# A change to a kernel

A Trainium2 kernel in Tile. Each change is traced through the code before it is run; then its result is given, and at the end why.

## The inputs

From the reference program:

~~~python
D_MODEL = 1024
BATCH = 1
SEQ = 512
DEPTH = 2
GRID_W = 64
CTX_LEN = 256
N_BRANCH = 4
BRANCH_W = 512
HY_CH = 512
HY_ORDER = 2
HY_BANDS = 16
HY_EMB = 1 + 2 * HY_BANDS
HY_FFN = 64
HY_MIN_DECAY = 3.07
HY_MAX_DECAY = 15.35
GA_HEADS = 4
GA_KV = 2
GA_HD = 128
ML_HEADS = 4
ML_HD = 128
ML_CHUNK = 64
ML_GATES = 2 * 2 * ML_HEADS
WA_HEADS = 8
WA_KV = 2
WA_HD = 64
WINDOW = 128
Q_BLOCK = 128
ROPE_BASE = 10000.0
D_FF = 4 * D_MODEL
EPS = 1e-6
NEG_INF = -1e30
HY_COLS = 3 * HY_CH
GA_COLS = (GA_HEADS + 2 * GA_KV) * GA_HD
ML_COLS = 4 * ML_HEADS * ML_HD + ML_GATES
WA_COLS = (WA_HEADS + 2 * WA_KV) * WA_HD
GATE_COLS = N_BRANCH * D_MODEL
N_IN = HY_COLS + GA_COLS + ML_COLS + WA_COLS + GATE_COLS
kernel_name = "hybrid_parallel_gated_diffusion_block"
_first_inputs = setup_inputs
_narrow_inputs = setup_inputs
~~~

The reference program's inputs, by name, type and shape:

~~~text
x: float32 [1, 512, 1024]
c: float32 [1, 1024]
ctx: float32 [1, 256, 1024]
c_ctx: float32 [1024]
w_mod: float32 [2, 1024, 6144]
b_mod: float32 [2, 6144]
ln1_g: float32 [2, 1024]
ln2_g: float32 [2, 1024]
w_in: float32 [2, 1024, 9488]
hy_conv_w: float32 [2, 3, 1536]
hy_conv_b: float32 [2, 1536]
hy_pe_w1: float32 [2, 33, 64]
hy_pe_b1: float32 [2, 64]
hy_freq: float32 [2, 2, 64]
hy_pe_w2: float32 [2, 64, 64]
hy_pe_b2: float32 [2, 64]
hy_pe_w3: float32 [2, 64, 2048]
hy_decay: float32 [2, 2048]
hy_skip: float32 [2, 2, 512]
ga_q_g: float32 [2, 128]
ga_k_g: float32 [2, 128]
ml_conv_w: float32 [2, 3, 1024]
ml_conv_b: float32 [2, 1024]
ml_gate_b: float32 [2, 16]
ml_norm_g: float32 [2, 512]
wa_sink: float32 [2, 8]
w_up: float32 [2, 4, 512, 1024]
w_out: float32 [2, 1024, 1024]
mlp_w1: float32 [2, 1024, 4096]
mlp_b1: float32 [2, 4096]
mlp_w2: float32 [2, 4096, 1024]
mlp_b2: float32 [2, 1024]
final_g: float32 [1024]
~~~

## The kernel

This version passes the check below. Parts that the changes do not touch are left out, as marked.

~~~python
import itertools
import math
from collections import deque
from contextlib import ExitStack
import numpy as np
import concourse.bass as bass
import concourse.tile as tile
from concourse import mybir
from concourse._compat import with_exitstack
F32 = mybir.dt.float32
F32R = mybir.dt.float32r
I32 = mybir.dt.int32
AF = mybir.ActivationFunctionType
ALU = mybir.AluOpType
AX = mybir.AxisListType
PSUM = bass.MemoryType.PSUM
DRAM = bass.MemoryType.DRAM
P = 128
D = 1024
KD = D // P
SEQ = 512
CTX = 256
TOT = SEQ + CTX
DEPTH = 2
EPS = 1e-6
NEG = -1e30
HY0, GA0, ML0, WA0, GT0 = 0, 1536, 2560, 4624, 5392
LAT = (0, SEQ)
CTXS = (SEQ, CTX)
# ... lines 30 to 38 stand in the diff
        self.lab, self.body, self.pre, self.kind, self.end, self.after = lab, body, pre, kind, end, after
        self.loaded = False
VROWS = [
    ("b_mod", 48), ("ln1_g", 8), ("ln2_g", 8), ("hy_conv_w", 36), ("hy_conv_b", 12), ("hy_skip", 8),
# ... lines 43 to 45 left out
def host_constants():
# ... lines 47 to 51 left out
    pos = np.arange(SEQ)
    row, col = (pos // 64).astype(f4), (pos % 64).astype(f4)
    for nm, hd in (("ga", 128), ("wa", 64)):
# ... lines 55 to 66 left out
        tt = np.arange(n // 2)
# ... lines 68 to 71 left out
        b0 = np.arange(n // 2)
# ... lines 73 to 87 left out
def hybrid_block(ctx: ExitStack, tc: tile.TileContext, I, C, out, dbg=None, stop=None):
    nc = tc.nc
    dbg = dbg or {}
    cp = ctx.enter_context(tc.tile_pool(name="const", bufs=1))
    hp = ctx.enter_context(tc.tile_pool(name="hpool", bufs=1))
    rp = ctx.enter_context(tc.tile_pool(name="raw", bufs=4))
    wp = ctx.enter_context(tc.tile_pool(name="wsplit", bufs=6))
    sp = ctx.enter_context(tc.tile_pool(name="slots", bufs=1))
    tp = ctx.enter_context(tc.tile_pool(name="tiny", bufs=18))
    pp = ctx.enter_context(tc.tile_pool(name="psum", bufs=1, space=PSUM))
    dp = ctx.enter_context(tc.tile_pool(name="scratch", bufs=1, space=DRAM))
    cnt, ph, clk, last, busy = [0], ["pre"], [0.0], [None], [False]
    def uid(s):
        cnt[0] += 1
        return f"{ph[0]}__{s}_{cnt[0]}"
    def slot(dt=F32, name="s"):
        return sp.tile([P, TOT], dt, tag="t", name=uid(name), bufs=NT)
    def big(dt=F32, name="s"):
        return sp.tile([P, 1024], dt, tag="s", name=uid(name), bufs=NS)
    def tiny(w, name="t"):
        return tp.tile([P, w], F32, tag=f"t{w}", name=uid(name))
    def p2():
        return pp.tile([P, 1024], F32, tag="p2", name=uid("p2"), bufs=2)
    def p1():
        return pp.tile([P, 512], F32, tag="p1", name=uid("p1"), bufs=2)
# ... lines 113 to 120 left out
    def acc_tile(segs, filler=False):
        if filler:
            return [(t0, n, pf1()[:, :n]) for t0, n in segs]
        w, t = span(segs), p2()
        return [(w.start, w.stop - w.start, t[:, w])]
    def dram(shape, name):
        return dp.tile(shape, F32, tag=name, name=name)
    def dump(name, ap, dst=None):
        if name in dbg:
            nc.sync.dma_start(dbg[name] if dst is None else dst(dbg[name]), ap)
    def const(name, shape, src=None, dt=F32, eng=None):
        t = cp.tile(shape, dt, tag=name, name=name)
        if src is not None:
            (eng or nc.sync).dma_start(t, src)
        return t
    def ts(o, i, a, b, op0, op1=None, eng=None):
        if op1 is None:
            (eng or nc.vector).tensor_scalar(o, i, a, None, op0)
        else:
            (eng or nc.vector).tensor_scalar(o, i, a, b, op0, op1)
    def tt(o, a, b, op, eng=None):
        (eng or nc.vector).tensor_tensor(o, a, b, op)
    def stt(o, a, s, b, op0, op1):
        nc.vector.scalar_tensor_tensor(o, a, s, b, op0, op1)
    def act(o, i, f, bias=0.0, scale=1.0, accum=None):
        if accum is None:
            nc.scalar.activation(o, i, f, bias=bias, scale=scale)
        else:
            nc.scalar.activation(o, i, f, bias=bias, scale=scale, accum_out=accum)
    def low(H, L, src, heng=None, leng=None):
# ... lines 151 to 154 left out
        tt(L, src, H.bitcast(F32), ALU.subtract, eng=leng)
    def after(ins, prev):
        if prev is not None:
            tc.add_manual_dep(ins.ins, prev.ins.name, mybir.DependencyInfo(
# ... lines 159 to 163 left out
    def mm(ps, a, b, start, stop_, pos=None):
        n = int(np.prod(ps.shape[1:]))
        if a.dtype == F32R:
            cost = n * (0.43e-3 if n >= 256 else 1.7e-3)
        else:
            cost = max(n * 1.7e-3, 0.214)
        if pos is None:
            in_order(nc.tensor.matmul(ps, lhsT=a, rhs=b, start=start, stop=stop_), cost)
        else:
            in_order(nc.tensor.matmul(ps, lhsT=a, rhs=b, start=start, stop=stop_, tile_position=pos),
                     cost * ps.shape[0] / P)
    def mm3(ps, a, b, start, stop_):
        mm(ps, a[0], b[0], start, False)
        mm(ps, a[0], b[1], False, False)
        mm(ps, a[1], b[0], False, stop_)
    def tr(o, i):
        n = i.partition_size() if hasattr(i, "partition_size") else i.shape[0]
        in_order(nc.tensor.transpose(o, i, ident[:n, :n]), 0.109)
    ident = const("ident", [P, P], C["ident"], eng=nc.scalar)
    mask_r = const("mask_r", [P, 3 * P], dt=F32R)
    ident_r = const("ident_r", [P, P], dt=F32R)
# ... lines 185 to 188 left out
    inv_d = const("inv_d", [P, 1])
# ... lines 190 to 198 left out
    vbase, r0 = {}, 0
    for nm, cnt_ in VROWS:
        vbase[nm] = r0
# ... lines 202 to 205 left out
        vt = cp.tile([P, 256], F32, tag=f"vec{l}", name=f"vec{l}")
# ... lines 207 to 227 left out
        def turn(early):
            ps = p1()
            if early:
                tr(ps[:, 0:EARLY], raw[0][0:EARLY, :P])
                nc.vector.tensor_copy(vt[:, 0:EARLY], ps[:, 0:EARLY])
                return
            for j in range(2):
                tr(ps[:, j * P : (j + 1) * P], raw[j][:, :P])
            nc.vector.tensor_copy(vt[:, EARLY:256], ps[:, EARLY:256])
        return vt, loads, turn
    def vcol(vt, nm, i=0):
        b = vbase[nm] + i
        return vt[:, b : b + 1]
    def rawtile():
        return rp.tile([P, 512], F32, tag="raw", name=uid("raw"))
# ... lines 243 to 245 left out
    def load(src):
        raw = rawtile().rearrange("p (k n) -> p k n", k=4)
        if callable(src):
            src(raw)
        else:
            newest[0] = nc.sync.dma_start(raw, src.rearrange("(k p) n -> p k n", p=P))
        H, L = whalf()
        low(H, L, raw, leng=nc.gpsimd)
# ... lines 254 to 271 stand in the diff
            clk[0] += lat or 0.0
    def span(segs):
        a = min(s[0] for s in segs)
# ... lines 275 to 289 stand in the diff
    cc = slot(name="cc")
    nc.sync.dma_start(cc[0:8, :P], I["c"].rearrange("a (k p) -> (a k) p", p=P))
    nc.sync.dma_start(cc[8:16, :P], I["c_ctx"].rearrange("(k p) -> k p", p=P))
    scp = const("scp", [P, KD, 32])
    nc.gpsimd.memset(scp, 0.0)
# ... lines 295 to 303 left out
    modT = [const(f"modT{l}", [P, 48, 2]) for l in range(DEPTH)]
# ... lines 305 to 312 left out
    def mod_block(l, vt, j):
        S = {}
        def pre(b, x):
            def f():
                S[b, x] = rawtile().rearrange("p (k n) -> p k n", k=4)
                c0 = j * 512 + b * P
                nc.sync.dma_start(S[b, x], I["w_mod"][l][512 * x : 512 * x + 512, c0 : c0 + P].rearrange("(k p) n -> p k n", p=P))
            return f
        def body(b, x):
# ... lines 322 to 332 left out
        def finish():
            mod_finish(l, vt, j, S["ev"])
            return
            yield
        lab = f"mod{l}"
        us = [Unit(lab, body(b, x), pre(b, x), "r", end=x == 1) for b in range(4) for x in range(2)]
# ... lines 339 to 372 stand in the diff
        def turn(e, ins):
            after(ins, tail.get(e))
# ... lines 375 to 382 stand in the diff
                for k in ks:
                    T[k] = slot(name="nt")
                def first(k):
# ... lines 386 to 392 stand in the diff
                        turn("A", A.activation(t, t, AF.Identity, bias=col(sh, k), scale=col(sc, k)))
                        turn("A", A.copy(H, t))
                        turn("P", G.tensor_tensor(L, t, H.bitcast(F32), ALU.subtract))
                    else:
# ... lines 397 to 403 stand in the diff
                second(4 * x)
                first(4 * x + 2)
                second(4 * x + 1)
                second(4 * x + 2)
                second(4 * x + 3)
        yield WT["nm"]
    def conv3(u, ps, w0, w1, w2, b):
        cuts = []
        for t0, n, ap in ps:
            cuts += [(t0, n, ap)] if n <= 512 else [(t0, 512, ap[:, :512]), (t0 + 512, n - 512, ap[:, 512:])]
        for t0, n, ap in cuts:
# ... lines 415 to 419 left out
    def sine(o, src, b, fr, n):
        a, r = fslot(name="sa"), fslot(name="sr")
        A, R = a[0:64, :n], r[0:64, :n]
# ... lines 423 to 430 left out
        return nc.scalar.activation(o, A, AF.Sin, bias=0.0, scale=1.0)
    def filter_hidden(l, n, eng):
# ... lines 433 to 435 left out
        eng.dma_start(mw[0:64, 64:128], I["hy_pe_w2"][l])
        cols = tiny(8, "fcol")
        for j, src in enumerate((I["hy_pe_b1"][l], I["hy_pe_b2"][l], I["hy_freq"][l, 0], I["hy_freq"][l, 1])):
            eng.dma_start(cols[0:64, j : j + 1], src.rearrange("(p o) -> p o", o=1))
        yield 5.0
        ps = pf1()
# ... lines 442 to 448 stand in the diff
        sine(h2[0:64, :n], ps[0:64, :n], cols[0:64, 1:2], cols[0:64, 3:4], n)
        sines[l, n] = nc.scalar.copy(h2s[0:64, :n], h2[0:64, :n])
        tt(h2s[64:128, :n], h2[0:64, :n], h2s[0:64, :n].bitcast(F32), ALU.subtract)
        hidden[l, n] = h2s
        yield 8.0
    hidden, sines, begun = {}, {}, set()
# ... lines 455 to 457 left out
        for nm in ("fc", "fs"):
# ... lines 459 to 476 left out
    def filter_spectrum(l, n, inputs):
        kt, nb = n // P, n // 256
        h2, sd = hidden[l, n], spec[l, n]
        tabs, rs, parts, fetch, ahead = inputs
        for i, (o, hf) in enumerate(parts):
# ... lines 482 to 512 left out
            for ri in range(2):
                for b in range(nb):
# ... lines 515 to 520 left out
                    od, kk = fslot(name="od"), fslot(name="kk")
# ... lines 522 to 530 left out
            pc = pf1()
            for c in range(2):
                mm(pc[:, c : c + 1], acc[:, c * P : (c + 1) * P], ones, True, True)
            r0 = o * 4 + hf * 2
            rsqrt_cols(rs[:, r0 : r0 + 2], pc[:, 0:2], 2)
            yield WT["sp4"]
    def filters(l, ns):
        for n in ns:
# ... lines 539 to 545 stand in the diff
            inputs = spectrum_inputs(l, n)
            yield 9.0
            yield from wait
# ... lines 549 to 555 stand in the diff
        while busy[0]:
# ... lines 557 to 571 stand in the diff
    def tokens_major(v, segs):
        dst = p2()
        for t0, n in segs:
# ... lines 575 to 581 stand in the diff
        nc.sync.dma_start(cos, C["wa_cos"])
        nc.sync.dma_start(sin, C["wa_sin"])
        sink = sinks[l]
        def rope(ps, sg):
# ... lines 586 to 599 left out
        half = lambda r: slice(64 * r, 64 * r + 64)
# ... lines 601 to 608 left out
        def stack_k(s):
            HH, L = [slot(F32R, "wkH") for _ in range(2)], slot(F32R, "wkL")
# ... lines 611 to 616 left out
        full = [LAT, CTXS]
        nblk = 6 if CTXS in segs else 4
        K, Q, Y, PY = {}, {}, {}, {}
        def query(j):
            def perm(raw, x):
                for r in range(2):
                    c0 = WA0 + (j + 4 * r) * 64
                    nc.sync.dma_start(raw[:, :, r * 64 : r * 64 + 64],
                                      wcols(I["w_in"][l][:, c0 : c0 + 64], x).rearrange("(k p) n -> p k n", p=P))
            def use(ps):
                Q[j] = rope(ps, segs)
            return 0, segs, perm, use
# ... lines 629 to 635 stand in the diff
        V = slot(name="wV")
        done = nc.vector.tensor_copy(V[:, :TOT], pt[:, :TOT])
        if l == 0:
            after(nc.vector.tensor_copy(mask_r, mask_w), done)
        kHH, kL = stack_k(rope2(*K[0], full))
        yield WT["waq"]
        Q[0] = stack_q(rope2(*Q[0], segs), segs)
# ... lines 643 to 647 left out
        def step(j, i, r):
                    X = Q[j][r]
                    tp_ = slice(0, P)
                    h = j + 4 * r
                    rr = slice(64 * r, 64 * r + 64)
                    tq = slice(i * P, (i + 1) * P)
                    if i < 4:
                        k0, k1 = max(0, (i - 1) * P), min(SEQ, (i + 2) * P)
# ... lines 656 to 692 stand in the diff
                    px = p2()
                    for b in range(o // P):
                        tr(px[:, b * P : (b + 1) * P], pr[:, b * P : (b + 1) * P])
# ... lines 696 to 719 left out
    def global_branch(l, vt, mov, segs, ymk):
        w = span(segs)
        full = [LAT, CTXS]
# ... lines 723 to 725 left out
        def take(ps, nm, lat=True):
# ... lines 727 to 759 left out
        K, Q, Y = {}, {}, {}
# ... lines 761 to 768 left out
        def query(h):
            def use(ps):
                Q[h] = take(ps, "ga_q_g")
            return GA0 + h * P, segs, None, use
# ... lines 773 to 827 left out
    def mlstm_branch(l, vt, mov, segs, ymk):
        w = span(segs)
        full = [LAT, CTXS]
# ... lines 831 to 835 left out
        W = []
# ... lines 837 to 862 left out
        b0 = vbase["ml_norm_g"]
# ... lines 864 to 867 left out
            def use(nm, f):
                def g(ps):
                    T[nm] = f(ps)
                return g
# ... lines 872 to 887 left out
        def columns():
# ... lines 889 to 902 left out
            B, A, M = slot(name="mB"), slot(name="mA"), slot(name="mM")
# ... lines 904 to 925 left out
            R = big(name="mR")
# ... lines 927 to 1157 left out
        done = set()
# ... lines 1159 to 1199 left out
    def gate_units(l, n, m, mov, segs, put, after=0.0):
        W, T = {}, {}
        src = I["w_in"][l][:, GT0 + n * D + m * P : GT0 + n * D + (m + 1) * P]
        def pre(x):
            def f():
                W[x] = load(wcols(src, x))
# ... lines 1206 to 1208 left out
                T["ps"] = acc_tile(segs, True)
# ... lines 1210 to 1213 left out
    def pipe(gens, depth=2):
# ... lines 1215 to 1233 left out
    jobs, side, mods = deque(), deque(), deque()
    cur = [None, 0.0, None]
    def prefetch():
        for q, kind in ((jobs, "w"), (mods, "r")):
            n = 1 if cur[0] is not None and cur[0].kind == kind else 0
            for u in itertools.islice(q, 6):
                if u.pre is None:
                    continue
                if n >= 2 or not u.loaded and u.after > clk[0] + 1e-6:
                    break
# ... lines 1244 to 1250 stand in the diff
            return [cur[2]] if cur[2] else []
        return [q for q in (side, mods, jobs) if q]
    def next_fill():
# ... lines 1254 to 1265 stand in the diff
            cur[2] = None if cur[0].end else q
            prefetch()
        if cur[1] > t:
            ph[0] = mine
# ... lines 1270 to 1277 left out
    def run(lab, gen, pace=0):
        ready, i = clk[0], 0
# ... lines 1280 to 1293 left out
    def drain():
        while cur[0] is not None or jobs or side or mods:
            if not fill_step():
                clk[0] = max(next_fill(), clk[0] + 0.05)
# ... lines 1298 to 1306 left out
        u.body = one(u)
        side.append(u)
    def up_weights(l, n, m):
        src = I["w_up"][l, n][:, m * P : (m + 1) * P]
# ... lines 1311 to 1323 left out
    def merge_units(l, n, mov, segs, yd, gd=None, first=False):
        w = span(segs)
        T = {}
        after = clk[0] + 6.0
# ... lines 1328 to 1363 left out
    def last_merge(l, n, gd, segs, yd, out_):
        w = span(segs)
        ys = y_load(yd, w, lambda: slot(F32R, "y0"), 3)
        Ws = [up_weights(l, n, m) for m in range(2)]
# ... lines 1368 to 1377 left out
        for m in range(KD):
# ... lines 1379 to 1395 left out
            H, L = yslot(), big(F32R, "mL")
            low(H[:, w], L[:, w], ac[:, w])
            out_.append((H, L))
    def residual(x, ps, g, k):
        for t0, n, ap in ps:
            for a, b, v in ((0, SEQ, 0), (SEQ, TOT, 1)):
# ... lines 1402 to 1435 stand in the diff
                H, L = yslot(), big(F32R, "aL")
# ... lines 1437 to 1448 stand in the diff
                        v = 0 if t0 == 0 else 1
# ... lines 1450 to 1462 stand in the diff
    toks, pbs = [], []
    silu_c()
    side_steps("spec0", filters(0, (SEQ, CTX)))
    fill_step()
    for j in range(6):
        t = big(name="xin")
        src = I["x"][0][j * P : (j + 1) * P, :] if j < 4 else I["ctx"][0][(j - 4) * P : (j - 3) * P, :]
        nc.sync.dma_start(t, src)
# ... lines 1471 to 1497 stand in the diff
                    k = half * 4 + kk
# ... lines 1499 to 1523 stand in the diff
    def mod_units(l, js):
        blocks = [mod_block(l, vts[l], j) for j in js]
        us = list(blocks[0][0])
        for a, b in zip(blocks, blocks[1:] + [None]):
            if b is not None:
# ... lines 1529 to 1546 stand in the diff
        for k in range(KD):
            if f"h{l}" in dbg:
                dump(f"h{l}", hH[:, k, :].bitcast(F32), lambda d, k=k: d[k])
        def late():
            spill(xs, w)
# ... lines 1552 to 1554 left out
        def store_to(n, m):
            def put(ps):
                sg = gslot()
                evac(sg, ps)
                nc.sync.dma_start(gd[n][m][:, w], sg[:, w])
# ... lines 1560 to 1579 stand in the diff
                vloads(True, nc.sync)
                vloads(False, nc.sync)
            if n == 0 and l == 0:
# ... lines 1583 to 1587 left out
            if n:
                jobs.extend(merge_units(l, n, mov, segs, yds[n], gd.get(n), first=n == 3))
        drain()
        sc2 = mod_scale(l, vt, 4, "ln2_g")
        run(f"mg0x{l}", merge)
        ts(modT[l][:, 16:24, :], modT[l][:, 16:24, :], 0.5, None, ALU.mult)
# ... lines 1594 to 1607 stand in the diff
                side_steps(f"spec{l + 1}", filters(l + 1, (SEQ,)))
            elif l + 1 < DEPTH:
# ... lines 1610 to 1618 stand in the diff
    pf = p1()
# ... lines 1620 to 1639 stand in the diff
        "mlp_w1", "mlp_b1", "mlp_w2", "mlp_b2", "final_g"]
def kernel(**inputs):
    import concourse.bacc as _bacc
# ... lines 1643 to 1645 left out
    def add(dst, name, key, a):
        a = np.ascontiguousarray(a)
        arrays[key] = a
        dst[name] = nc.dram_tensor(key, a.shape, mybir.dt.from_np(a.dtype), kind="ExternalInput").ap()
# ... lines 1650 to 1658 left out
~~~

## The check

Each version is built for the chip and then run in the instruction-level simulator with its race detector on. The run must end, and the outputs must be finite and agree with the reference within bounds. A version can fail by a data race, a semaphore race, a deadlock, NaN or inf, wrong values, a read of memory that it has not written, or a refusal by the build. The simulator fills memory that was never written with NaN and refuses most reads of bytes that still belong to an earlier tile. Tile gives a tile its slot at its first write; tiles of one tag take their slots in the order in which the code first writes them, while other ready work may be reordered; a deadlock over slots is found when the kernel is built.

## Change 1, to the kernel above

~~~diff
--- before.py
+++ after.py
@@ -30,9 +30,9 @@
 NT, NS = 17, 8
 LEAD = 7.0
 PACE = {"hy0": 6, "hy1": 0}
-WT = {"wa1": 4.0, "wa2": 1.2, "waq": 6.0, "wak": 3.0, "gap": 5.0, "gaq": 2.0, "ga1": 4.0, "ga2": 1.4, "gas": 6.0,
+WT = {"wa1": 4.0, "wa2": 1.4, "waq": 6.0, "wak": 3.0, "gap": 5.0, "gaq": 2.0, "ga1": 4.0, "ga2": 1.4, "gas": 6.0,
      "mla": 5.0, "mlb": 3.5, "mlc": 1.7, "mld": 4.0, "mlh": 5.0, "ml1": 1.0, "ml2": 5.0, "ml3": 2.5, "hy1": 3.0, "hy2": 1.6, "hy3": 4.5, "hy4": 5.0, "hy5": 3.0,
-     "sp1": 3.0, "sp2": 2.5, "sp3": 1.2, "sp4": 0.5, "eager": 1, "hold": 0.5, "lr": 7.0, "ns": 2.5, "nm": 3.0}
+     "sp1": 3.0, "sp2": 2.5, "sp3": 1.2, "sp4": 0.5, "eager": 1, "hold": 0.5, "lr": 7.0, "gr": 5.0, "lw": 7.0, "x0": 9.0, "x2": 18.0, "x3": 5.9, "ns": 2.3, "nm": 3.0, "n1": 2.0}
 MAGIC = 12582912.0
 class Unit:
     def __init__(self, lab, body, pre=None, kind=None, end=False, after=0.0):
@@ -254,18 +254,21 @@
         return H, L
     def wcols(src, x):
         return src[512 * x : 512 * x + 512]
-    def proj(ps, halves, mov):
+    def proj(pieces, halves, mov):
         last_ = len(halves) - 1
         for x, half in enumerate(halves):
             if half is None:
                 continue
             H, L = half
-            for t0, n, ap in ps:
+            for t0, n, ap in pieces:
                 for a, c in [(t0, n)] if n <= 512 else [(t0, 512), (t0 + 512, n - 512)]:
+                    ps, q = ap[:, a - t0 : a - t0 + c], slice(a, a + c)
                     for k in range(4):
                         bH, bL = mov(4 * x + k)
-                        mm3(ap[:, a - t0 : a - t0 + c], (H[:, k, :], L[:, k, :]), (bH[:, a : a + c], bL[:, a : a + c]),
-                            x == 0 and k == 0, x == last_ and k == 3)
+                        mm(ps, H[:, k, :], bH[:, q], x == 0 and k == 0, False)
+                        mm(ps, H[:, k, :], bL[:, q], False, False)
+                    for k in range(4):
+                        mm(ps, L[:, k, :], mov(4 * x + k)[0][:, q], False, x == last_ and k == 3)
                     yield 0.0
     def now(g):
         for lat in g:
@@ -275,15 +278,18 @@
         b = max(s[0] + s[1] for s in segs)
         return slice(a, b)
     def rsqrt_cols(o, src, n, scale=1.0):
-        a, y, t = tiny(8, "ra"), tiny(8, "ry"), tiny(8, "rt")
-        A, Y, T = a[:, :n], y[:, :n], t[:, :n]
+        a, y, t, p = (tiny(8, x) for x in ("ra", "ry", "rt", "rp"))
+        A, Y, T, Q = a[:, :n], y[:, :n], t[:, :n], p[:, :n]
         ts(A, src, scale, EPS, ALU.mult, ALU.add)
-        ts(Y.bitcast(I32), A.bitcast(I32), -0.5, float(0x5F3759DF), ALU.mult, ALU.add)
-        ts(A, A, -0.5, None, ALU.mult)
-        for i in range(3):
-            tt(T, Y, Y, ALU.mult)
-            tt(T, T, A, ALU.mult)
-            stt(o if i == 2 else Y, T, 1.5, Y, ALU.add, ALU.mult)
+        ts(Y.bitcast(I32), A.bitcast(I32), -0.5, float(0x5F1FFFF9), ALU.mult, ALU.add)
+        tt(T, Y, Y, ALU.mult)
+        stt(T, T, -0.703952253, A, ALU.mult, ALU.mult)
+        stt(Y, T, 1.681914091, Y, ALU.add, ALU.mult)
+        tt(T, Y, Y, ALU.mult)
+        tt(T, T, A, ALU.mult)
+        ts(Q, T, 0.375, -1.25, ALU.mult, ALU.add)
+        tt(Q, Q, T, ALU.mult)
+        stt(o, Q, 1.875, Y, ALU.add, ALU.mult)
     def bcast_cols(ps, cols, n):
         for j in range(n):
             mm(ps[:, j * P : (j + 1) * P], cols[:, j : j + 1].to_broadcast([P, P]), ident, True, True)
@@ -339,34 +345,41 @@
         return us, Unit(lab, finish(), end=True)
     def mod_scale(l, vt, which, gname):
         t = cp.tile([P, KD, 2], F32, tag=f"msc{l}{which}", name=f"msc{l}_{which}")
-        g = vt[:, vbase[gname] : vbase[gname] + KD].unsqueeze(2).to_broadcast([P, KD, 2])
-        stt(t, modT[l][:, which * 8 : which * 8 + 8, :], 1.0, g, ALU.add, ALU.mult)
+        for x in range(2):
+            mod_scale_half(t, l, vt, which, gname, x)
         return t
-    def rms_stat(xs, segs, got, by_seg=False):
-        w = span(segs)
-        a = slot(name="ssq")
-        if by_seg:
-            order = [(k, slice(t0, t0 + n)) for t0, n in segs for k in range(KD)]
-        else:
-            order = [(k, w) for k in range(KD - 1)] + [(KD - 1, slice(t0, t0 + n)) for t0, n in segs]
-        for k, q in order:
-            if k == 0:
-                act(a[:, q], xs[0][:, q], AF.Square)
-            else:
-                s2 = slot(name="sq")
-                act(s2[:, q], xs[k][:, q], AF.Square)
-                tt(a[:, q], a[:, q], s2[:, q], ALU.add, eng=nc.gpsimd if k % 3 == 0 and not by_seg else None)
-        yield 8.0
-        ps, pb, r = p1(), p2(), tiny(8, "r")
-        for t0, n in segs:
-            for j in range(t0 // P, (t0 + n) // P):
-                mm(ps[:, j : j + 1], a[:, j * P : (j + 1) * P], inv_d, True, True)
-            js = slice(t0 // P, (t0 + n) // P)
-            rsqrt_cols(r[:, js], ps[:, js], js.stop - js.start)
+    def mod_scale_half(t, l, vt, which, gname, x):
+        g0, k0 = vbase[gname] + 4 * x, which * 8 + 4 * x
+        g = vt[:, g0 : g0 + 4].unsqueeze(2).to_broadcast([P, 4, 2])
+        stt(t[:, 4 * x : 4 * x + 4, :], modT[l][:, k0 : k0 + 4, :], 1.0, g, ALU.add, ALU.mult)
+    def rms_stat(xs, a, t0, n):
+        q, js = slice(t0, t0 + n), range(t0 // P, (t0 + n) // P)
+        act(a[:, q], xs[0][:, q], AF.Square)
+        for k in range(1, KD):
+            s2 = slot(name="sq")
+            act(s2[:, q], xs[k][:, q], AF.Square)
+            if k < KD - 1:
+                tt(a[:, q], a[:, q], s2[:, q], ALU.add, eng=nc.gpsimd if k % 3 == 0 else None)
+        yield WT["n1"]
+        ps, r = p1(), tiny(8, "r")
+        for x, t in enumerate((a, s2)):
+            for j in js:
+                mm(ps[:, 4 * x + j - js[0] : 4 * x + j - js[0] + 1], t[:, j * P : (j + 1) * P], inv_d, True, True)
+        m = tiny(8, "m")
+        nc.vector.tensor_copy(m[:, : len(js)], ps[:, : len(js)])
+        tt(m[:, : len(js)], m[:, : len(js)], ps[:, 4 : 4 + len(js)], ALU.add)
+        rsqrt_cols(r[:, : len(js)], m[:, : len(js)], len(js))
         yield WT["ns"]
-        bcast_cols(pb, r, w.stop // P)
-        got.append(pb)
-    def norm_mod(xs, segs, pb, sc, sh, hH, hL):
+        pb = p1()
+        bcast_cols(pb, r, len(js))
+        return lambda c0, c: pb[:, c0 - t0 : c0 - t0 + c]
+    def norm_piece(xs, a, piece, made, done, sc, sh, hH, hL):
+        while piece not in made:
+            yield 0.3
+        pbf = yield from rms_stat(xs, a, *piece)
+        yield from norm_mod(xs, [piece], pbf, sc, sh, hH, hL)
+        done.add(piece)
+    def norm_mod(xs, segs, pbf, sc, sh, hH, hL, ready=lambda x: True):
         w = span(segs)
         pc = slot(name="rs")
         tail = {}
@@ -375,8 +388,11 @@
             tail[e] = ins
         A, V, G = nc.scalar, nc.vector, nc.gpsimd
         for x in range(2):
+            while not ready(x):
+                yield 0.3
             for t0, n in segs:
-                q, v = slice(t0, t0 + n), 0 if t0 == 0 else 1
+                q, v = slice(t0, t0 + n), 0 if t0 < SEQ else 1
+                pb = pbf(t0, n) if x == 0 else None
                 ks = range(4 * x, 4 * x + 4)
                 T = {}
                 col = lambda m, k: m[:, k, v : v + 1]
@@ -386,7 +402,7 @@
                     if k % 4 == 3:
                         turn("P", G.tensor_tensor(T[k][:, q], xs[k][:, q], pc[:, q], ALU.mult))
                     else:
-                        turn("V", V.scalar_tensor_tensor(T[k][:, q], xs[k][:, q], col(sc, k), pb[:, q], ALU.mult, ALU.mult))
+                        turn("V", V.scalar_tensor_tensor(T[k][:, q], xs[k][:, q], col(sc, k), pc[:, q] if x else pb, ALU.mult, ALU.mult))
                 def second(k):
                     t, H, L = T[k][:, q], hH[:, k, q], hL[:, k, q]
                     if k % 4 == 3:
@@ -397,7 +413,7 @@
                         turn("A", A.activation(H, t, AF.Identity, bias=col(sh, k)))
                         turn("V", V.scalar_tensor_tensor(L, t, col(sh, k), H.bitcast(F32), ALU.add, ALU.subtract))
                 if x == 0:
-                    turn("A", A.copy(pc[:, q], pb[:, q]))
+                    turn("A", A.copy(pc[:, q], pb))
                 first(4 * x + 3)
                 first(4 * x)
                 first(4 * x + 1)
@@ -442,7 +458,7 @@
         mm(ps[0:64, :n], mw[0:33, 0:64], zt[0:33, :n], True, True)
         h1 = fslot(name="h1")
         sine(h1[0:64, :n], ps[0:64, :n], cols[0:64, 0:1], cols[0:64, 2:3], n)
-        yield 6.0
+        yield max(6.0, 17.0 - clk[0])
         ps = pf1()
         mm(ps[0:64, :n], mw[0:64, 64:128], h1[0:64, :n], True, True)
         h2, h2s = fslot(name="h2"), yslot()
@@ -539,7 +555,7 @@
             wait = filter_hidden(l, n, nc.scalar if l == 0 and n == SEQ else nc.sync)
             next(wait)
             yield 0.0
-            if l:
+            if n == SEQ:
                 yield from wait
                 while l not in begun:
                     yield 0.5
@@ -549,7 +565,7 @@
             yield from filter_spectrum(l, n, inputs)
     def hview(hH, hL):
         return lambda k: (hH[:, k, :], hL[:, k, :])
-    def intake(l, specs, mov):
+    def intake(l, specs, mov, paired=None):
         def weights(col, segs, permute, use):
             w = I["w_in"][l][:, col : col + P]
             return [load((lambda raw, x=x: permute(raw, x)) if permute else wcols(w, x)) for x in range(2)]
@@ -557,15 +573,41 @@
             yield 0.4
         busy[0] = True
         ahead = weights(*specs[0])
+        if paired:
+            second = weights(*specs[1])
         yield LEAD
         for i, (col, segs, permute, use) in enumerate(specs):
             W = ahead
+            if paired and i < 2:
+                if i == 0:
+                    Ws = W, second
+                    ps2 = [acc_tile(t[1]) for t in specs[:2]]
+                    yield from paired(ps2, Ws, mov)
+                else:
+                    ahead = weights(*specs[2])
+                use(ps2[i])
+                continue
             if i + 1 < len(specs):
                 ahead = weights(*specs[i + 1])
             ps = acc_tile(segs)
             yield from proj(ps, W, mov)
             use(ps)
         busy[0] = False
+    def by_halves(ps, W, mov):
+        for x in range(2):
+            for a in range(2):
+                yield from proj(ps[a], [None] * x + [W[a][x]] + [None] * (1 - x), mov)
+    def by_pieces(pieces, done):
+        def f(ps, W, mov):
+            for t0, n in pieces:
+                while (t0, n) not in done:
+                    yield 0.3
+                for a in range(2):
+                    yield from proj([(t0, n, cutout(ps[a], t0, n))], W[a], mov)
+        return f
+    def cutout(ps, t0, n):
+        b0, _, ap = next(p for p in ps if p[0] <= t0 and t0 + n <= p[0] + p[1])
+        return ap[:, t0 - b0 : t0 - b0 + n]
     def evac(dst, ps, f=None):
         for t0, n, ap in ps:
             (f or nc.scalar.copy)(dst[:, t0 : t0 + n], ap)
@@ -575,7 +617,7 @@
             for j in range(t0 // P, (t0 + n) // P):
                 tr(dst[:, j * P : (j + 1) * P], v[:, j * P : (j + 1) * P])
         return dst
-    def window_branch(l, vt, mov, segs, ymk, late):
+    def window_branch(l, vt, mov, segs, ymk, late, paired):
         w = span(segs)
         cs = big(name="wcs")
         cos, sin = cs[:, 0:512], cs[:, 512:1024]
@@ -629,7 +671,7 @@
         def use_k(ps):
             K[0] = rope(ps, full)
         vs = slot(name="vT")
-        yield from intake(l, [(WA0 + 640, full, None, lambda ps: evac(vs, ps)), (WA0 + 512, full, None, use_k), query(0)], mov)
+        yield from intake(l, [(WA0 + 640, full, None, lambda ps: evac(vs, ps)), (WA0 + 512, full, None, use_k), query(0)], mov, paired)
         ts(sink[:, 8:16], sink[:, 0:8], 8.0, None, ALU.mult)
         late()
         pt = tokens_major(vs, full)
@@ -656,37 +698,20 @@
                     else:
                         k0, k1 = 0, 0
                     nb = k1 - k0
-                    ss = p2()
-                    c0 = 256 if nb <= 256 else 512
+                    ss, w0, o = p2(), 512 - nb, nb + 256
+                    nc.vector.tensor_copy(ss[:, TOT : TOT + 1], sink[:, 8 + h : 9 + h])
                     if nb:
-                        mm(ss[:, 0:nb], X[:, tq], kHH[r][:, k0:k1], True, False)
-                        mm(ss[:, 0:nb], X[rr, tq], kL[rr, k0:k1], False, False)
+                        mm(ss[:, w0:512], X[:, tq], kHH[r][:, k0:k1], True, False)
+                        mm(ss[:, w0:512], X[rr, tq], kL[rr, k0:k1], False, False)
                         m0 = P if i == 0 else 0
-                        mm(ss[:, 0:nb], ident_r, mask_r[:, m0 : m0 + nb], False, True)
-                    else:
-                        c0 = 0
-                    mm(ss[:, c0 : c0 + 256], X[:, tq], kHH[r][:, SEQ:TOT], True, False)
-                    mm(ss[:, c0 : c0 + 256], X[rr, tq], kL[rr, SEQ:TOT], False, True)
+                        mm(ss[:, w0:512], ident_r, mask_r[:, m0 : m0 + nb], False, True)
+                    mm(ss[:, 512:TOT], X[:, tq], kHH[r][:, SEQ:TOT], True, False)
+                    mm(ss[:, 512:TOT], X[rr, tq], kL[rr, SEQ:TOT], False, True)
                     st = tiny(8, "wst")
                     pr = slot(name="wp")
-                    runs = [(0, c0 + 256)] if c0 <= nb else [(0, nb), (c0, 256)]
-                    for x, (a, n) in enumerate(runs):
-                        nc.vector.tensor_reduce(st[:, x : x + 1], ss[:, a : a + n], AX.X, ALU.max)
-                    if len(runs) == 2:
-                        stt(st[:, 2:3], st[:, 0:1], st[:, 1:2], sink[:, 8 + h : 9 + h], ALU.max, ALU.max)
-                        ts(st[:, 2:3], st[:, 2:3], -0.125, None, ALU.mult)
-                    else:
-                        ts(st[:, 2:3], st[:, 0:1], sink[:, 8 + h : 9 + h], -0.125, ALU.max, ALU.mult)
-                    o = 0
-                    for x, (a, n) in enumerate(runs):
-                        act(pr[:, o : o + n], ss[:, a : a + n], AF.Exp, bias=st[:, 2:3], scale=0.125,
-                            accum=st[:, 3 + x : 4 + x])
-                        o += n
-                    act(st[:, 5:6], sink[:, h : h + 1], AF.Exp, bias=st[:, 2:3])
-                    if len(runs) == 2:
-                        stt(st[:, 6:7], st[:, 3:4], st[:, 4:5], st[:, 5:6], ALU.add, ALU.add)
-                    else:
-                        tt(st[:, 6:7], st[:, 3:4], st[:, 5:6], ALU.add)
+                    nc.vector.tensor_reduce(st[:, 0:1], ss[:, w0 : TOT + 1], AX.X, ALU.max)
+                    ts(st[:, 1:2], st[:, 0:1], -0.125, None, ALU.mult)
+                    act(pr[:, 0 : o + 1], ss[:, w0 : TOT + 1], AF.Exp, bias=st[:, 1:2], scale=0.125, accum=st[:, 6:7])
                     nc.vector.reciprocal(st[:, 7:8], st[:, 6:7])
                     ts(pr[:, 0:o], pr[:, 0:o], st[:, 7:8], None, ALU.mult)
                     yield WT["wa1"]
@@ -1244,7 +1269,7 @@
                 if not u.loaded:
                     ph[0] = u.lab
                     u.pre()
-                    u.loaded, u.after = True, clk[0] + (LEAD if kind == "w" else WT["lr"])
+                    u.loaded, u.after = True, clk[0] + WT["lw" if kind == "w" else "lr"]
                 n += 1
     def queues():
         if cur[2] is not None:
@@ -1254,12 +1279,20 @@
         if cur[0] is not None:
             return cur[1]
         return min([q[0].after for q in queues()] + [1e9])
+    def ready(q, t):
+        for u in q:
+            if u.after > t or u.pre and not u.loaded:
+                return False
+            if u.end:
+                return True
+            t += WT["gr"] if u.kind == "w" else 0.1
+        return True
     def fill_step():
         mine, t = ph[0], clk[0] + 1e-6
         if cur[0] is None:
             prefetch()
             ph[0] = mine
-            q = next((q for q in queues() if q[0].after <= t and (q[0].loaded or not q[0].pre)), None)
+            q = next((q for q in queues() if ready(q, t)), None)
             if q is None or q is jobs and cur[2] is None and side and side[0].after <= t + WT["hold"]:
                 return False
             cur[0], cur[1] = q.popleft(), 0.0
@@ -1402,34 +1435,50 @@
                 a, b = max(a, t0), min(b, t0 + n)
                 if a < b:
                     stt(x[:, a:b], ap[:, a - t0 : b - t0], g[:, k, v : v + 1], x[:, a:b], ALU.mult, ALU.add)
-    def out_proj(l, mov, segs):
-        xs = []
+    def out_proj(l, mov, segs, xs, pieces, made):
         w = span(segs)
+        last2 = []
         for k in range(KD):
             x = slot(name="x")
             nc.sync.dma_start(x[:, w], xd[k][:, w])
             W = [load(wcols(I["w_out"][l][:, k * P : (k + 1) * P], h)) for h in range(2)]
             ps = acc_tile(segs)
-            now(proj(ps, W, lambda i: mov[i]))
-            residual(x, ps, modT[l][:, 16:24, :], k)
             xs.append(x)
             if k == KD - 2:
                 prefetch()
                 ph[0] = f"out{l}"
-        return xs
-    def mlp(l, vt, xs, mov, segs, near_end):
+            if k < KD - 2:
+                yield from proj(ps, W, lambda i: mov[i])
+                residual(x, ps, modT[l][:, 16:24, :], k)
+            else:
+                last2.append((k, W, ps))
+        for t0, n in pieces:
+            for k, W, ps in last2:
+                part = [(t0, n, cutout(ps, t0, n))]
+                yield from proj(part, W, lambda i: mov[i])
+                residual(xs[k], part, modT[l][:, 16:24, :], k)
+            made.add((t0, n))
+    def mlp(l, vt, xs, mov, segs, near_end, first2, pieces, made, tail):
         w = span(segs)
         g2 = modT[l][:, 40:48, :]
         gb = const(f"g2b{l}", [P, 16])
         gbv = gb.rearrange("p (k v) -> p k v", v=2)
         tt(gbv, g2, vt[:, vbase["mlp_b2"] : vbase["mlp_b2"] + KD].unsqueeze(2).to_broadcast([P, KD, 2]), ALU.mult)
+        def weights1(f):
+            return [load(wcols(I["mlp_w1"][l][:, f * P : (f + 1) * P], h)) for h in range(2)]
         def up(c):
-            a = []
+            a, early = [], []
             for j in range(4):
                 f = c * 4 + j
-                ps = acc_tile(segs)
-                W = [load(wcols(I["mlp_w1"][l][:, f * P : (f + 1) * P], h)) for h in range(2)]
-                yield from proj(ps, W, mov)
+                if c == 0 and j < 2:
+                    if j == 0:
+                        early = [(acc_tile(segs), weights1(i)) for i in range(2)]
+                        yield from first2([e[0] for e in early], [e[1] for e in early], mov)
+                    ps = early[j][0]
+                else:
+                    ps = acc_tile(segs)
+                    W = weights1(f)
+                    yield from proj(ps, W, mov)
                 r, q = slot(name="mr"), slot(name="mq")
                 evac(r, ps, lambda d, a: act(d, a, AF.Relu, bias=vcol(vt, "mlp_b1", f)))
                 tt(q[:, w], r[:, w], r[:, w], ALU.mult, eng=nc.gpsimd)
@@ -1437,12 +1486,12 @@
                 low(H[:, w], L[:, w], q[:, w])
                 a.append((H, L))
             return a
+        def weights2(c, m):
+            return load(I["mlp_w2"][l][c * 512 : (c + 1) * 512, m * P : (m + 1) * P])
         def down(c, a):
             for m in range(KD):
-                if c == 7 and m in (1, 6):
-                    near_end(m == 6)
                 ps = acc_tile(segs)
-                W = load(I["mlp_w2"][l][c * 512 : (c + 1) * 512, m * P : (m + 1) * P])
+                W = weights2(c, m)
                 yield from proj(ps, [W], lambda k: a[k])
                 if c == 0:
                     for t0, n in segs:
@@ -1450,13 +1499,30 @@
                         q = slice(t0, t0 + n)
                         ts(xs[m][:, q], xs[m][:, q], gbv[:, m, v : v + 1], None, ALU.add)
                 residual(xs[m], ps, g2, m)
+        def down_last(a):
+            last2 = []
+            for m in range(KD):
+                if m in (1, 6):
+                    near_end(m == 6)
+                W, ps = weights2(7, m), acc_tile(segs)
+                if m < KD - 2:
+                    yield from proj(ps, [W], lambda k: a[k])
+                    residual(xs[m], ps, g2, m)
+                else:
+                    last2.append((m, W, ps))
+            for t0, n in pieces:
+                for m, W, ps in last2:
+                    part = [(t0, n, cutout(ps, t0, n))]
+                    yield from proj(part, [W], lambda k: a[k])
+                    residual(xs[m], part, g2, m)
+                made.add((t0, n))
         prev = None
         for c in range(8):
             a = yield from up(c)
             if prev is not None:
                 yield from down(c - 1, prev)
             prev = a
-        yield from down(7, prev)
+        tail.append(down_last(prev))
     full = [LAT, CTXS]
     vts = {}
     xs = [slot(name="x") for _ in range(KD)]
@@ -1471,27 +1537,31 @@
         toks.append(t)
     vts[0], vloads0, vturn = load_vectors(0)
     vloads0(True, nc.sync)
-    fill_step()
     stage = [hp.tile([P, KD * TOT], F32, tag=t, name=uid("stage")).rearrange("p (u n) -> p u n", n=512) for t in ("hH", "hL")]
     early = []
+    EARLY_BLOCKS = (0, 2, 1, 3)
     mask_w = slot(name="mask_w")[:, : 3 * P]
-    for i in range(8):
-        j, x = i // 2, i % 2
-        src = I["w_mod"][0][512 * x : 512 * x + 512, j * 512 : (j + 1) * 512].rearrange("(k p) n -> p k n", p=P)
-        if i == 6:
-            nc.sync.dma_start(mask_w, C["mask_w"])
-        if j < 3:
-            dst = stage[i // 3][:, (i % 3) * 4 : (i % 3) * 4 + 4, :]
-            nc.sync.dma_start(dst, src)
-            early += [dst[:, k, :] for k in range(4)]
-        else:
-            for y in range(2):
-                dst = big(name="stage").rearrange("p (u n) -> p u n", n=512)
-                nc.sync.dma_start(dst, src[:, 2 * y : 2 * y + 2, :])
-                early += [dst[:, k, :] for k in range(2)]
-    def turn_x():
+    def load_block(i):
+        for x in range(2):
+            j = EARLY_BLOCKS[i]
+            src = I["w_mod"][0][512 * x : 512 * x + 512, j * 512 : (j + 1) * 512].rearrange("(k p) n -> p k n", p=P)
+            if i < 2:
+                dst = stage[i][:, 4 * x : 4 * x + 4, :]
+                nc.sync.dma_start(dst, src)
+                early.extend(dst[:, k, :] for k in range(4))
+            else:
+                for y in range(2):
+                    dst = big(name="stage").rearrange("p (u n) -> p u n", n=512)
+                    nc.sync.dma_start(dst, src[:, 2 * y : 2 * y + 2, :])
+                    early.extend(dst[:, k, :] for k in range(2))
+    for i in range(4):
+        load_block(i)
+    nc.sync.dma_start(mask_w, C["mask_w"])
+    def stat_x():
+        ss, r = const("ss", [P, 12]), tiny(8, "r")
         for pr in range(3):
-            yield max(0.0, 9.0 + 3.0 * pr - clk[0])
+            yield max(0.0, WT["x0"] + 3.0 * pr - clk[0])
+            c = slice(pr * 256, pr * 256 + 256)
             for half in range(2):
                 ps = p2()
                 for kk in range(4):
@@ -1499,25 +1569,43 @@
                     for j in range(2):
                         tr(ps[:, kk * 256 + j * P : kk * 256 + (j + 1) * P], toks[2 * pr + j][:, k * P : (k + 1) * P])
                 for kk in range(4):
-                    (nc.scalar.copy if kk % 2 else nc.vector.tensor_copy)(
-                        xs[half * 4 + kk][:, pr * 256 : pr * 256 + 256], ps[:, kk * 256 : kk * 256 + 256])
-    def stat_x():
-        yield from turn_x()
-        yield from rms_stat(xs, full, pbs, by_seg=True)
+                    nc.vector.tensor_copy(xs[half * 4 + kk][:, c], ps[:, kk * 256 : kk * 256 + 256])
+            for j in (2 * pr, 2 * pr + 1):
+                sq = slot(name="sq")
+                for x in range(2):
+                    act(sq[:, :512], toks[j][:, 512 * x : 512 * x + 512], AF.Square, accum=ss[:, 6 * x + j : 6 * x + j + 1])
+        tt(ss[:, 0:6], ss[:, 0:6], ss[:, 6:12], ALU.add)
+        rsqrt_cols(r[:, 0:6], ss[:, 0:6], 6, scale=1.0 / D)
+        yield WT["ns"]
+        pb = p2()
+        bcast_cols(pb, r, 6)
+        pbs.append(pb)
     def early_mod():
         turn_c()
-        yield max(0.0, 22.0 - clk[0])
+        yield max(0.0, WT["x2"] - clk[0])
         vturn(True)
-        for j in range(4):
-            yield max(0.0, 23.0 + 5.9 * j - clk[0])
+        for i, j in enumerate(EARLY_BLOCKS):
+            yield max(0.0, WT["x2"] + 1.0 + WT["x3"] * i - clk[0])
             ps = pf1()
             for k in range(KD):
                 g = k % 4
-                mm(ps[32 * g : 32 * g + 32, :], scp[:, k, :], early[8 * j + k], k < 4, k >= 4, pos=(0, 32 * g))
+                mm(ps[32 * g : 32 * g + 32, :], scp[:, k, :], early[8 * i + k], k < 4, k >= 4, pos=(0, 32 * g))
             ev = gslot()
             nc.scalar.copy(ev[:, 0:512], ps)
             yield 1.0
             mod_finish(0, vts[0], j, ev)
+            if i % 2:
+                mod_scale_half(sc1, 0, vts[0], 1, "ln1_g", i // 2)
+                scaled.add(i // 2)
+        begun.add(0)
+    sc1, scaled = cp.tile([P, KD, 2], F32, tag="msc01", name="msc0_1"), set()
+    def first_norm():
+        while 0 not in scaled or not pbs:
+            yield 0.3
+        hH, hL = (hp.tile([P, KD, TOT], F32R, tag=t, name=uid(t)) for t in ("hH", "hL"))
+        first.extend((hH, hL))
+        yield from norm_mod(xs, full, lambda t0, n: pbs[0][:, t0 : t0 + n], sc1, modT[0][:, 0:8, :], hH, hL, lambda x: x in scaled)
+    first = []
     def spill(xs, w):
         for k in range(KD):
             after(nc.sync.dma_start(xd[k][:, w], xs[k][:, w]), newest[0])
@@ -1529,18 +1617,28 @@
                 us += b[0]
             us.append(a[1])
         return us
-    run("mod0", pipe([stat_x(), early_mod()]))
+    def norms(pieces, made, sc, sh, hH, hL):
+        hdone.clear()
+        a = slot(name="ssq")
+        return [norm_piece(xs, a, p, made, hdone, sc, sh, hH, hL) for p in pieces]
+    def then(done, pieces, f):
+        while not all(p in done for p in pieces):
+            yield 0.5
+        f()
+    hdone = set()
+    run("mod0", pipe([stat_x(), early_mod(), first_norm()], 3))
     for l in range(DEPTH):
         segs = full if l < DEPTH - 1 else [LAT]
         w = span(segs)
         vt = vts[l]
-        sc1 = mod_scale(l, vt, 1, "ln1_g")
-        hH = hp.tile([P, KD, TOT], F32R, tag="hH", name=uid("hH"))
-        hL = hp.tile([P, KD, TOT], F32R, tag="hL", name=uid("hL"))
         begun.add(l)
-        if l:
-            run(f"norm{l}", rms_stat(xs, full, pbs))
-        run(f"norm{l}", norm_mod(xs, full, pbs[-1], sc1, modT[l][:, 0:8, :], hH, hL))
+        if l == 0:
+            hH, hL = first
+        else:
+            sc1 = mod_scale(l, vt, 1, "ln1_g")
+            hH = hp.tile([P, KD, TOT], F32R, tag="hH", name=uid("hH"))
+            hL = hp.tile([P, KD, TOT], F32R, tag="hL", name=uid("hL"))
+            before = tail + norms(full, made, sc1, modT[l][:, 0:8, :], hH, hL)
         if l + 1 < DEPTH:
             vts[l + 1], vloads, vturn1 = load_vectors(l + 1)
         mov = hview(hH, hL)
@@ -1560,20 +1658,26 @@
             return put
         if l == 0:
             mods.extend(mod_units(l, range(4, 12)))
-        for n in (2, 0):
-            for m in range(KD):
-                jobs.extend(gate_units(l, n, m, mov, segs, store_to(n, m)))
+        def first_jobs():
+            for n in (2, 0):
+                for m in range(KD):
+                    jobs.extend(gate_units(l, n, m, mov, segs, store_to(n, m)))
+        if l == 0:
+            first_jobs()
         yds = {}
         for n, lab, branch in ((3, "wa", window_branch), (1, "ga", global_branch), (2, "ml", mlstm_branch),
                                (0, "hy", hyena_branch)):
             yds[n], mk = ymaker(l, n, segs)
             res, extra = [], []
             if n == 3:
-                extra = [late]
+                extra = [late, by_pieces(full, hdone) if l else by_halves]
             elif n == 0:
                 merge = last_merge(l, 0, gd[0], segs, yds[0], res)
                 extra = [lambda: next(merge)]
-            run(f"{lab}{l}", branch(l, vt, mov, segs, mk, *extra), pace=PACE.get(f"{lab}{l}", 0))
+            strand = branch(l, vt, mov, segs, mk, *extra)
+            if l and n == 3:
+                strand = pipe(before + [then(hdone, full, first_jobs), strand], 9)
+            run(f"{lab}{l}", strand, pace=PACE.get(f"{lab}{l}", 0))
             if n == 3 and l == 0:
                 vturn(False)
             if n == 2 and l == 0:
@@ -1594,14 +1698,12 @@
         ph[0] = f"out{l}"
         if l + 1 < DEPTH:
             mods.extend(mod_units(l + 1, range(4)))
-        xs = out_proj(l, res, segs)
-        for k in range(KD):
-            dump(f"xm{l}", xs[k][:, w], lambda d, k=k: d[k][:, w])
         hH = hp.tile([P, KD, TOT], F32R, tag="hH", name=uid("hH"))
         hL = hp.tile([P, KD, TOT], F32R, tag="hL", name=uid("hL"))
-        run(f"nrm2x{l}", rms_stat(xs, segs, pbs))
-        run(f"nrm2x{l}", norm_mod(xs, segs, pbs[-1], sc2, modT[l][:, 24:32, :], hH, hL))
-        def next_layer(late):
+        pieces = segs if len(segs) > 1 else [(0, 256), (256, 256)]
+        xs, made, tail, xmade = [], set(), [], set()
+        before = [out_proj(l, res, segs, xs, pieces, xmade)] + norms(pieces, xmade, sc2, modT[l][:, 24:32, :], hH, hL)
+        def next_layer(late, l=l):
             mine = ph[0]
             if l + 1 < DEPTH and not late:
                 drain()
@@ -1610,9 +1712,8 @@
                 mods.extend(mod_units(l + 1, range(4, 12)))
                 prefetch()
             ph[0] = mine
-        run(f"mlp{l}", mlp(l, vt, xs, hview(hH, hL), segs, next_layer), pace=10)
-        for k in range(KD):
-            dump(f"xo{l}", xs[k][:, w], lambda d, k=k: d[k][:, w])
+        body = mlp(l, vt, xs, hview(hH, hL), segs, next_layer, by_pieces(pieces, hdone), pieces, made, tail)
+        run(f"mlp{l}", pipe(before + [body], 9), pace=10)
     ph[0] = "fin"
     fg = slot(name="fg")
     nc.sync.dma_start(fg[0:8, :P], I["final_g"].rearrange("(k p) -> k p", p=P))
@@ -1620,20 +1721,26 @@
     tr(pf[:, 0:8], fg[0:8, :P])
     fgc = tiny(8, "fgc")
     nc.vector.tensor_copy(fgc, pf[:, 0:8])
-    run("fin", rms_stat(xs, [LAT], pbs))
-    pb = pbs[-1]
-    for k in range(KD):
-        stt(xs[k][:, :SEQ], xs[k][:, :SEQ], fgc[:, k : k + 1], pb[:, :SEQ], ALU.mult, ALU.mult)
-    for j in range(4):
-        ps = p2()
+    a = slot(name="ssq")
+    def finish(t0, n):
+        while (t0, n) not in made:
+            yield 0.3
+        pbf = yield from rms_stat(xs, a, t0, n)
+        q = slice(t0, t0 + n)
         for k in range(KD):
-            tr(ps[:, k * P : (k + 1) * P], xs[k][:, j * P : (j + 1) * P])
-        o = big(name="o")
-        if j % 2:
-            nc.scalar.copy(o, ps)
-        else:
-            nc.vector.tensor_copy(o, ps)
-        nc.sync.dma_start(out[0][j * P : (j + 1) * P, :], o)
+            stt(xs[k][:, q], xs[k][:, q], fgc[:, k : k + 1], pbf(t0, n), ALU.mult, ALU.mult)
+        yield 2.0
+        for j in range(t0 // P, (t0 + n) // P):
+            ps = p2()
+            for k in range(KD):
+                tr(ps[:, k * P : (k + 1) * P], xs[k][:, j * P : (j + 1) * P])
+            o = big(name="o")
+            if j % 2:
+                nc.scalar.copy(o, ps)
+            else:
+                nc.vector.tensor_copy(o, ps)
+            nc.sync.dma_start(out[0][j * P : (j + 1) * P, :], o)
+    run("fin", pipe(tail + [finish(*p) for p in pieces], 9))
 _INS = ["x", "c", "ctx", "c_ctx", "w_mod", "b_mod", "ln1_g", "ln2_g", "w_in", "hy_conv_w", "hy_conv_b",
         "hy_pe_w1", "hy_pe_b1", "hy_freq", "hy_pe_w2", "hy_pe_b2", "hy_pe_w3", "hy_decay", "hy_skip",
         "ga_q_g", "ga_k_g", "ml_conv_w", "ml_conv_b", "ml_gate_b", "ml_norm_g", "wa_sink", "w_up", "w_out",
~~~

### Trace

1. The diff, hunk by hunk.
- `WT` gains keys (`gr`, `lw`, `x0`, `x2`, `x3`, `n1`), pacing only.
- `proj` takes `pieces` and moves the L products last.
- `rsqrt_cols` has a new seed and a fourth `t8` tile.
- `mod_scale` is split in halves; `rms_stat` works per piece with `p1` tiles; `norm_piece` is new; `norm_mod` takes `pbf` and `ready`.
- Filter pacing changes. `intake` gains `paired`; `by_halves`, `by_pieces`, `cutout` are new.
- The window softmax puts the sink in column 768 of `ss`.
- `ready(q, t)` gates fills.
- `out_proj` becomes a generator, and its last two columns and those of `mlp` go by piece; `down_last` moves into the next run.
- Startup: stage order, `stat_x`, `first_norm`. The tail of the kernel is by piece.

2. `proj`. For each piece and each half, k=0..3 issue HH and HL, then four LH. Start is at x==0,k==0 on the first product; stop is at x==last,k==3 on the last. The sum is the same 12 products per half. Pieces in one bank at layer 1 are (0,256) and (256,256). Does the second start harm the first? The Trainium skill's PSUM page says `first_mm` clears bits over the bank, not data, and piece 0 is complete in each tile before piece 1 starts there. No loss.

3. `by_halves` gives `[W0, None]`, then `[None, W1]`. `last_` is 1 in both, so the start falls only in the first call and the stop only in the second. The two accumulators are separate `p2` tiles, four banks. LAT sits in bank 0 and CTX in bank 1 of each, so the open groups never share a bank.

4. `rsqrt_cols`. First step: T = -0.70395·A·Y², Y = (T+1.68191)·Y. Second: T = A·Y², Q = (0.375T-1.25)·T, o = (Q+1.875)·Y, the cubic step. At T=1, Q+1.875 = 1. The 6e-4 error left by the first step cubes away. `A` is no longer scaled by -0.5 and no later line expects it.

5. Window softmax. i=0: k1=256, nb=256, w0=256, o=512. i=1: nb=384, w0=128, o=640. i=4: nb=0, w0=512, o=256. The read `ss[:, w0 : TOT + 1]` has 769-w0 = o+1 columns, matching `pr[:, 0 : o + 1]`, at most 641 of 768. Column 768 is in bank 1, where `mm(ss[:, 512:TOT] ... True` follows. Does that start destroy the sink? It clears bits only, and no matmul writes column 768. The column holds 8·sink, and scale 0.125 gives exp(sink-max), so the accumulated sum includes the sink term. `sink[:, 8:16]` is written before. VectorE writes fp32 there, which is legal.

6. `rms_stat`. `a` holds k=0..6 and `s2` holds k=7; `ps` columns 0..3 and 4..7 receive the two sums, CTX using 0..1 and 4..5. The add reads `m` and one PSUM input. Correct. `pb` is `p1` and is read without a yield after it is written, so two `p1` slots suffice with two pieces in flight.

7. Startup. Blocks (0,2,1,3) give chunks 0-3, 8-11, 4-7, 12-15, so `mod_scale_half` 0 after i=1 has both shift and scale of k=0..3, and half 1 follows after i=3. Does `first_norm` overwrite staging in tag `hH`/`hL`? It waits for `scaled` 0, and by then blocks i=0,1, the only ones in `stage`, were read. Blocks i=2,3 are `big` tiles. Order closes it.

8. `big` tiles: 6 tokens plus 8 stages against 8 slots. Six stages wait for tokens. The token readers need `ident`, `p2`, xs and `sq` slots, none depending on later stages. `mask_w` is first written after the stages and ahead of xs in tag `t`; its DMA is itself ready, and ready work may pass a waiting DMA. No cycle follows.

9. `stat_x`: accumulators 6x+j fill all 12 columns, x=0 and x=1 are summed, and scale is 1/D. `pb` is a `p2` held until half 0 of `first_norm`; the transposes have finished with theirs.

10. Layer change. `before = tail + norms(...)`: the `tail` list is filled when `mlp` ends, and `run` has ended it. `sc1 = mod_scale(1...)` now comes before the `drain()` inside `near_end(False)`. Is `modT[1]` written? The 32 units of blocks 0..3 were queued before `out_proj` and have all of `out_proj` and fifteen phases of the MLP to fill. They are very likely emitted, although no printed line forces it.

11. PSUM at the joins. `last2` holds both `p2` slots while `paired` owns two more tiles, first written only after `hdone`. For LAT that takes n1+ns+nm = 7.3 after `made`, while the remaining CTX work of `down_last` is 24 matmuls near 0.11, about 2.6. In `out_proj` at layer 1 it is 48 near 0.11, about 5.3. Both end before the new tiles are written.

12. Weight slots, pool `wsplit` with bufs=6. At the layer change: `intake` holds 4 halves, `last2` 2, total 6, which fits. At the MLP: `early` holds 4 halves and `out_proj`'s `last2` 4, total 8 if the body is advanced before `out_proj` loads k=7. If so, W7 waits for slots whose readers wait for `hdone`: a cycle. The order is set by `pipe`, whose lines are left out, as is `whalf`. `out_proj` yields 0.0 throughout and stands first, so a pipe that prefers the first ready strand finishes it before the body loads. The printed lines do not settle this.

13. Tag `t`: 8 xs, `ssq`, two `sq`, `rs`, four `nt` make 16 of 17. T is used without a yield. `next_layer` binds `l=l`. `made` and `hdone` are tested with the same tuples they receive. The final `finish` waits on `made` for each piece.

14. Weighing: arithmetic, bank groups and names close. The riskiest new access is column 768 of `ss` beside a start in its bank, closed by bits-only clearing. The leftover is the weight-slot cycle of step 12, then the early `mod_scale` of step 10; neither is shown to occur. The forecast is a pass, with a slot deadlock as the main alternative.

Verdict before the run: it passes the check (chance of passing: 71 in 100).

### Result

The version read memory that it had not written, or went out of bounds.

~~~text
RuntimeError: Attempt to read data for sbuf tensor modT1_106 (id: 17) accessed memory that's uninitialized
~~~

## Trying a fix

Step 10 named this fault: the tensor in the message, `modT1_106`, is read by `mod_scale` at the layer change before queued mod units have written it. A repair must empty the queues first; a `drain()` directly before that read keeps `down_last` overlapped with the window branch.

~~~diff
--- before.py
+++ after.py
@@ -1636,4 +1636,5 @@
             hH, hL = first
         else:
+            drain()
             sc1 = mod_scale(l, vt, 1, "ln1_g")
             hH = hp.tile([P, KD, TOT], F32R, tag="hH", name=uid("hH"))
~~~

All mod units of blocks 0 to 3, with their finishing units, are emitted before `mod_scale` and before `norm_mod` reads the shifts. Blocks 4 to 11 are queued in the tail and drained before their first use. The call stands between two runs, when no intake or `last2` tile is open, so it adds little slot pressure. The remaining risk is a second fault that the stopped run hid; the build, however, had already completed once. Chance of passing: 84 in 100.

The patched version passed the check.

The run confirms that the early read caused the stop, and the patch cures it; the patched version was not run on a chip. The try's "must empty the queues first" is too strong: `mod_scale` reads only chunks 8 to 15, so it is enough that the finishing units of blocks 2 and 3 are traced before it, whatever else is still queued. With the patch, all leftover mod units are emitted before `down_last` starts.

## Why change 1 failed

Tile orders a read only behind writes already traced; a writer traced later is placed after the read. This rests on the code's tracing order and the message. Before the change, `down` called `near_end` at `c == 7`, inside the MLP run, so its `drain()` came ahead of the next layer's `mod_scale`. `tail.append(down_last(prev))` only stores that call for the next run.

A chip would be harmed: the scale would be built from whatever SBUF held.

The trace in hindsight. Step 10 stood at the fault and let it go. It noted that `sc1 = mod_scale(1...)` "now comes before the `drain()` inside `near_end(False)`", then closed with "very likely emitted, although no printed line forces it". Its 32 body units omit the four `finish` units that hold `mod_finish`, and whether all of them ran was assumed from the amount of filler time. Fillers give no guarantee, and step 14 then ranked this below the slot cycle.

The weight-slot cycle of step 12 rests on lines that the patched version keeps unchanged, and that version builds and runs, so it did not occur there. The failing build also got past slot allocation, since the message comes from executing a read.

To carry over. When a generator's tail is deferred into a later run, list every flush or drain inside it and check that each tensor which that flush completed is still written, in tracing order, before its first read; filler time that is probably enough closes nothing.
